# A change to a kernel

A Trainium2 kernel in raw Bass. Each change is traced through the code before it is run; then its result is given, and at the end why.

## The inputs

From the reference program:

~~~python
D_MODEL = 1024
BATCH = 1
SEQ = 256
DEPTH = 2
ATTN_HEADS = 8
HEAD_DIM = 64
ATTN_WIDTH = ATTN_HEADS * HEAD_DIM
LRU_BLOCKS = 8
LRU_BLOCK_W = 64
LRU_WIDTH = LRU_BLOCKS * LRU_BLOCK_W
MIX_WIDTH = ATTN_WIDTH + LRU_WIDTH
IN_COLS = 3 * ATTN_WIDTH + 2 * LRU_WIDTH
DILATED_PAIRS = ((128, 1), (512, 4), (2048, 16))
Q_BLOCK = 128
ROT_DIM = HEAD_DIM // 4
ROPE_THETA = 500000.0
ATTN_SCALE = 1.0 / math.sqrt(HEAD_DIM)
NEG_INF = -1e30
CONV_W = 4
LRU_C = 8.0
D_FF = 3584
N_EXPERTS = 8
TOP_K = 2
N_DENSE = (DEPTH + 1) // 2
N_MOE = DEPTH // 2
RMS_EPS = 1e-6
kernel_name = "hymba_dilated_rglru_moe_trunk"
_drawn_inputs = setup_inputs
def setup_inputs(seed: int = 0) -> dict:
    key = jax.random.key(seed)
    ks = jax.random.split(key, 26)
    f32 = jnp.float32
    def nrm(k, shape, fan_in):
        return jax.random.normal(k, shape, f32) * (fan_in ** -0.5)
    def gain(k, shape):
        return 1.0 + 0.02 * jax.random.normal(k, shape, f32)
    x = jax.random.normal(ks[0], (BATCH, SEQ, D_MODEL), f32)
    offset = jax.random.randint(ks[1], (BATCH, 1), 0, 4096, dtype=jnp.int32)
    positions = (offset + jnp.arange(SEQ, dtype=jnp.int32)[None, :]).astype(jnp.int32)
    u = jax.random.uniform(ks[2], (DEPTH, LRU_WIDTH), f32, 0.9, 0.999)
    a0 = u ** (1.0 / LRU_C)
    lru_lambda = jnp.log(a0) - jnp.log1p(-a0)
    return {
        "x": x,
        "positions": positions,
        "pre_mix_g": gain(ks[3], (DEPTH, D_MODEL)),
        "w_in": nrm(ks[4], (DEPTH, D_MODEL, IN_COLS), D_MODEL),
        "conv_w": nrm(ks[5], (DEPTH, CONV_W, LRU_WIDTH), CONV_W),
        "conv_b": 0.02 * jax.random.normal(ks[6], (DEPTH, LRU_WIDTH), f32),
        "w_rgate": nrm(ks[7], (DEPTH, LRU_BLOCKS, LRU_BLOCK_W, LRU_BLOCK_W), LRU_BLOCK_W),
        "b_rgate": 0.02 * jax.random.normal(ks[8], (DEPTH, LRU_WIDTH), f32),
        "w_igate": nrm(ks[9], (DEPTH, LRU_BLOCKS, LRU_BLOCK_W, LRU_BLOCK_W), LRU_BLOCK_W),
        "b_igate": 0.02 * jax.random.normal(ks[10], (DEPTH, LRU_WIDTH), f32),
        "lru_lambda": lru_lambda,
        "attn_out_g": gain(ks[11], (DEPTH, ATTN_WIDTH)),
        "lru_out_g": gain(ks[12], (DEPTH, LRU_WIDTH)),
        "w_out": nrm(ks[13], (DEPTH, MIX_WIDTH, D_MODEL), MIX_WIDTH),
        "post_mix_g": gain(ks[14], (DEPTH, D_MODEL)),
        "pre_ffn_g": gain(ks[15], (DEPTH, D_MODEL)),
        "post_ffn_g": gain(ks[16], (DEPTH, D_MODEL)),
        "dense_w_gate": nrm(ks[17], (N_DENSE, D_MODEL, D_FF), D_MODEL),
        "dense_w_up": nrm(ks[18], (N_DENSE, D_MODEL, D_FF), D_MODEL),
        "dense_w_down": nrm(ks[19], (N_DENSE, D_FF, D_MODEL), D_FF),
        "router_w": nrm(ks[20], (N_MOE, D_MODEL, N_EXPERTS), D_MODEL),
        "moe_w_gate": nrm(ks[21], (N_MOE, N_EXPERTS, D_MODEL, D_FF), D_MODEL),
        "moe_w_up": nrm(ks[22], (N_MOE, N_EXPERTS, D_MODEL, D_FF), D_MODEL),
        "moe_w_down": nrm(ks[23], (N_MOE, N_EXPERTS, D_FF, D_MODEL), D_FF),
    }
def setup_inputs(seed=0):
    import zlib
    import numpy as np
    out = dict(_drawn_inputs(seed))
    spreads = {}
    factors = {'b_rgate': 8.0, 'b_igate': 8.0}
    for name, (base, spread) in spreads.items():
        noise = np.random.default_rng([zlib.crc32(name.encode()), seed]).standard_normal(out[name].shape)
        drawn = base * np.exp(spread * noise) if base else spread * noise
        out[name] = __import__('jax').numpy.asarray(drawn.astype(out[name].dtype))
    for name, factor in factors.items():
        out[name] = (out[name] * factor).astype(out[name].dtype)
    return out
~~~

## The kernel

This version passes the check below. Parts that the changes do not touch are left out, as marked.

~~~python
from contextlib import ExitStack
import math
import numpy as np
import concourse.bass as bass
from concourse import mybir
F32 = mybir.dt.float32
F32R = mybir.dt.float32r
I32 = mybir.dt.int32
ALU = mybir.AluOpType
ACT = mybir.ActivationFunctionType
AX_X = mybir.AxisListType.X
P = 128
T = 256
TT = T // P
D = 1024
DK = D // P
LAYERS = 2
HEADS, DH = 8, 64
AW = HEADS * DH
LW = 512
LJ = LW // P
# ... lines 22 to 25 left out
EXPERTS = 8
EPS = 1e-6
# ... lines 28 to 32 left out
AHEAD = 7
FC = UCOLS // DK
NCH = FF // FC
FPC = FC // P
EC = 512
ENC = FF // EC
ETC = EC // P
C = 128
NCHUNK = -(-T // C)
NCAND = (NCHUNK - 1) * EXPERTS
# ... lines 43 to 49 stand in the diff
    for c in range(1, NCH):
        order += [("gate", c), ("up", c), ("down", c - 1)]
    return order + [("down", NCH - 1)]
# ... lines 53 to 62 left out
PRE = []
for _l in range(LAYERS):
    PRE += [("in", _l, i) for i in range(len(IN_ORDER))]
# ... lines 66 to 69 left out
assert NEU % RING == 0 and (2 * NEU) % AHEAD == 0
PRE_AT = {u: n for n, u in enumerate(PRE)}
PARAM_COLS = [("conv_w", LAYERS * LJ * TAPS),
              ("conv_b", LAYERS * LJ), ("b_rgate", LAYERS * LJ), ("b_igate", LAYERS * LJ),
              ("lru_lambda", LAYERS * LJ), ("lru_out_g", LAYERS * LJ),
              ("router_w", DK * EXPERTS)]
# ... lines 76 to 108 left out
PRE_MIX, ATTN, POST_MIX, PRE_FFN, POST_FFN = range(5)
STATS = [(0, PRE_MIX, _t) for _t in range(TT)]
for _l in range(LAYERS):
    STATS += [(_l, ATTN, _t) for _t in range(TT)]
    STATS += [(_l, w, _t) for _t in range(TT) for w in (POST_MIX, PRE_FFN)]
# ... lines 114 to 117 left out
def build(nc, x, positions, consts, params, gains, attn_gains, gate_blocks, in_units, out_units,
          dense_gate, dense_up, dense_down, moe_gate, moe_up, moe_down, out):
    with ExitStack() as ctx:
        def sb(name, shape, dt=F32):
            return ctx.enter_context(nc.sbuf_tensor(name, shape, dt))
        def sem(name):
            return ctx.enter_context(nc.semaphore(name))
# ... lines 125 to 133 left out
        qk = sb("qk", [P, TT, 2 * AW])
        lru_y = sb("lru_y", [P, LJ, T])
        lru_a = sb("lru_a", [P, LJ, T])
        lru_b = sb("lru_b", [P, LJ, T])
        lru_d = sb("lru_d", [P, LJ, T])
# ... lines 139 to 142 left out
        ones = sb("ones", [P, P])
# ... lines 144 to 158 left out
        msR = sb("msR", [P, TT])
        invR = sb("invR", [P, TT])
        scaleA = sb("scaleA", [P, LAYERS, TT])
        epsA = sb("epsA", [P, LAYERS, TT])
        epsR = sb("epsR", [P, LAYERS, TT])
# ... lines 164 to 206 left out
        psum = ctx.enter_context(nc.psum_tensor("psum", [P, 8, 512], F32))
        ps = [psum[:, i, :] for i in range(8)]
        COMB_BANKS = (2, 3, 6, 7)
        SCORE_BANKS = (0, 4)
# ... lines 211 to 227 left out
        half_done = sem("half_done")
# ... lines 229 to 232 left out
        norm_tr = sem("norm_tr")
        hT_hi_ready = sem("hT_hi_ready")
        hT_ready = sem("hT_ready")
        angles_ready = sem("angles_ready")
        cs_ready = sem("cs_ready")
# ... lines 238 to 242 left out
        gelu_ready = sem("gelu_ready")
# ... lines 244 to 248 left out
        rec_ready = sem("rec_ready")
        rec2_ready = sem("rec2_ready")
        ssR_ready = sem("ssR_ready")
        msR_ready = sem("msR_ready")
        epsR_ready = sem("epsR_ready")
        epsA_ready = sem("epsA_ready")
# ... lines 255 to 257 left out
        qk_evac = sem("qk_evac")
# ... lines 259 to 364 left out
        def _(pool):
            pool.wait_ge(std_ready, stat(0, PRE_FFN, TT - 1) + 1)
            pool.memset(flat(lru_g), 0.0).then_inc(rows_zero, 1)
            pool.wait_ge(std_ready, stat(1, PRE_FFN, TT - 1) + 1)
# ... lines 369 to 383 left out
        def _(pe):
            def product(dst, stationary, moving, start, stop):
                s_hi, s_lo = stationary
                m_hi, m_lo = moving
                pe.matmul(dst, s_hi, m_hi, start=start, stop=False)
                pe.matmul(dst, s_hi, m_lo, start=False, stop=False)
                return pe.matmul(dst, s_lo, m_hi, start=False, stop=stop)
            def warm(n, bank):
                for _ in range(n):
                    pe.matmul(ps[bank], ones[:, :], ones[:, :].unsqueeze(1).to_broadcast([P, 4, P]),
                              start=True, stop=True)
            def half_at(h):
                return w_hi[:, h % AHEAD, :], w_lo[:, h % AHEAD, :]
            def cols(w, lo, n, width):
                return lambda k: tuple(v[:, k * width + lo:k * width + lo + n] for v in w)
            def hT(k, a=0, b=T):
                return hT_hi[:, k, a:b], hT_lo[:, k, a:b]
            def turn_rows_of(n, tt):
                for half in range(2):
                    pe.wait_ge(hn_ready, 2 * (TT * n + tt) + half + 1)
                    for k in range(4):
                        kk = 4 * half + k
# ... lines 406 to 413 stand in the diff
                    pe.wait_ge(consts_loaded, 16)
# ... lines 415 to 430 stand in the diff
                        for k in range(4):
# ... lines 432 to 454 stand in the diff
                for j in range(LJ):
                    pe.wait_ge(conv_ready, LJ * layer + j + 1)
                    for g in range(2):
# ... lines 458 to 469 stand in the diff
                    for t in range(4):
                        for tt in range(TT):
                            mm = pe.transpose(ps[bank + t // 2][:, (t % 2) * T + tt * P:(t % 2) * T + tt * P + P],
                                              qk[:, tt, half * AW + t * P:half * AW + (t + 1) * P], ident)
                    mm.then_inc(qk_tr, 1)
                def values(n, at, s, tt):
                    if tt == 0:
                        pe.wait_ge(lo_ready, 2 * n + s + 1)
                    w = cols(half_at(2 * n + s), 0, FC, FC)
                    for k in range(4):
                        mm = product(ps[2 + tt][:, at * FC:(at + 1) * FC], hT(4 * s + k, tt * P, (tt + 1) * P), w(k),
                                     start=(s == 0 and k == 0), stop=(s == 1 and k == 3))
                    if tt == TT - 1:
# ... lines 483 to 499 stand in the diff
                    if h >= 2:
                        pe.wait_ge(masked_ready, HEADS * layer + h)
# ... lines 502 to 533 left out
                def project(n, s, k, tiles=range(TT)):
                    if 0 in tiles:
                        pe.wait_ge(lo_ready, 2 * n + s + 1)
                    for tt in tiles:
                        for half in range(2):
                            w = cols(half_at(2 * n + s), half * 512, 512, D)(0)
                            mm = product(ps[2 + 2 * tt + half], hT(k, tt * P, (tt + 1) * P), w,
                                         start=(k == LJ), stop=(k == LJ - 1))
                    if TT - 1 in tiles:
                        mm.then_inc(half_done, 1)
                    return mm
                def recurrent(p):
                    if p == 0:
# ... lines 547 to 552 stand in the diff
                    if h < HEADS and h % 2 == 0:
                        scores(h)
                    if h == 0:
# ... lines 556 to 559 left out
                    if h >= 4:
                        recurrent(h - 4)
                    if h >= 2:
# ... lines 563 to 568 stand in the diff
                warm(2, 1)
                def turn_out(tt):
                    pe.wait_ge(on_ready, TT * layer + tt + 1)
# ... lines 572 to 583 left out
            def last_two(n):
                def piece(back, s, tt):
# ... lines 586 to 591 left out
                    for half in range(2):
                        w = cols(half_at(h), half * 512, 512, D)(0)
                        mm = product(ps[2 + 2 * tt + half], a, w, start=False, stop=(back == 0 and s == 1))
# ... lines 595 to 597 left out
                piece(1, 0, 1).then_inc(half_done, 1)
                piece(0, 0, 0)
                piece(0, 1, 0).then_inc(tile0_done, 1)
                piece(1, 1, 1).then_inc(half_done, 1)
                piece(0, 0, 1).then_inc(half_done, 1)
                piece(0, 1, 1).then_inc(half_done, 1)
            def dense():
                norm_transposes(0, PRE_FFN)
                for n, (kind, c) in enumerate(DENSE_UNITS):
                    n += PRE_AT[("gate", 0, 0)]
                    bank = 6 if kind == "up" else 0
# ... lines 609 to 619 left out
                    for s in range(2):
                        if (kind, c) == ("gate", 0):
                            norm_wait(0, PRE_FFN, s)
                        pe.wait_ge(lo_ready, 2 * n + s + 1)
                        if kind == "down":
                            f = FPC * (c % 2) + s
                            for tt in range(TT):
                                a = (act_hi[:, f, tt * P:(tt + 1) * P], act_lo[:, f, tt * P:(tt + 1) * P])
                                for half in range(2):
                                    w = cols(half_at(2 * n + s), half * 512, 512, D)(0)
                                    mm = product(ps[2 + 2 * tt + half], a, w, start=(c == 0 and s == 0),
# ... lines 631 to 640 left out
                        mm.then_inc(half_done, 1)
# ... lines 642 to 645 left out
            for k in range(DK):
                if k % 4 == 0:
                    norm_wait(1, PRE_FFN, k // 4)
# ... lines 649 to 661 left out
            pe.matmul(ps[4][:, 2 * EXPERTS:4 * EXPERTS], ones[:, :], both, start=True, stop=True).then_inc(slots_mm, 1)
# ... lines 663 to 681 left out
            def expert_item(item, final):
# ... lines 683 to 687 left out
                for n, (kind, c, i) in enumerate(EXPERT_UNITS):
# ... lines 689 to 705 left out
                    if final and (kind, c, i) == ("down", ENC - 1, 1):
# ... lines 707 to 715 left out
                        mm.then_inc(half_done, 2)
                        continue
                    for s in range(2):
# ... lines 719 to 727 left out
                        else:
                            w = cols(half_at(h), 0, EC, EC)
                            for k in range(2):
                                kk = 4 * i + 2 * s + k
                                mm = product(ps[2 * (c % 2) + (kind == "up")], hT(kk, 0, C), w(k),
                                             start=(kk == 0), stop=(kk == DK - 1))
                        mm.then_inc(half_done, 1)
# ... lines 735 to 746 left out
        def _(act):
# ... lines 748 to 767 left out
            def split_hi(h, item=None):
                n = h // 2
                loaded, done = 16 * (n // RING + 1), h - AHEAD + 1
                if item is not None:
# ... lines 772 to 774 left out
                if h >= AHEAD:
                    act.wait_ge(half_done, done)
                act.activation(w_hi[:, h % AHEAD, :], ring[:, n % RING, (h % 2) * HCOLS:(h % 2 + 1) * HCOLS],
                               ACT.Copy).then_inc(hi_ready, 1)
            def keep_up(units, halves=AHEAD):
                while split_next[0] < 2 * units + halves:
                    split_hi(split_next[0])
                    split_next[0] += 1
            def sumsq(r, rows, scale=1.0 / D, floor=None):
                if r >= 1:
                    act.wait_ge(sumsq_ready, r)
                act.activation(junk[:, 0:rows.free_size()], rows, ACT.Square,
                               accum_out=ssq[:, r:r + 1]).then_inc(sumsq_ready, 1)
                act.wait_ge(sumsq_ready, r + 1)
                act.activation(std[:, r:r + 1], ssq[:, r:r + 1], ACT.Sqrt, scale=scale,
                               bias=eps[:, :] if floor is None else floor).then_inc(std_ready, 1)
            def load_sqrt():
                act.activation(table[:, :], eps[:, :], ACT.Sqrt)
            def sumsq_x(n, tt):
# ... lines 794 to 797 left out
                sumsq(stat(n // 2, PRE_FFN if n % 2 else PRE_MIX, tt), xs[:, tt, :])
            def tokens_of(tt):
                return psum[:, 2 + 2 * tt:4 + 2 * tt, :].rearrange("p a b -> p (a b)")
# ... lines 801 to 806 left out
            def norm_site(n, layer, which, tile1_halves):
                floors = [epsR[:, layer, tt:tt + 1] if which == POST_MIX else None for tt in range(TT)]
                load_sqrt()
                act.wait_ge(tile0_done, n)
# ... lines 811 to 816 stand in the diff
                norm_hi(n, 0)
                sumsq_x(n, 1)
                norm_hi(n, 1)
            def small_functions():
                act.wait_ge(params_loaded, 16)
                a, b = PAR["router_w"]
                act.activation(rw_hi[:, :, :], par[:, a:b].rearrange("p (k e) -> p k e", k=DK),
                               ACT.Copy).then_inc(rw_hi_ready, 1)
                act.wait_ge(angles_ready, 1)
                act.activation(cs[:, :, :, :], small[:, 2:4, :, :], ACT.Sin).then_inc(cs_ready, 1)
# ... lines 827 to 829 left out
            def mixer(layer):
                first = PRE_AT[("in", layer, 0)]
# ... lines 832 to 836 left out
                    norm_hi(0, 1)
                keep_up(first)
# ... lines 839 to 856 stand in the diff
                    bank = ps[j]
                    act.activation(lru_a[:, j, :], bank[:, 0:T], ACT.Sigmoid, bias=pc("b_rgate", layer * LJ + j))
                    act.activation(lru_b[:, j, :], bank[:, T:2 * T], ACT.Sigmoid,
                                   bias=pc("b_igate", layer * LJ + j)).then_inc(sigmoids, 1)
                act.wait_ge(sigmoids, LJ * (layer + 1))
                for j in range(LJ):
                    act.activation(lru_d[:, j, :], lru_a[:, j, :], ACT.Exp,
                                   scale=sp[:, 2, layer * LJ + j:layer * LJ + j + 1]).then_inc(decay_ready, 1)
                act.wait_ge(decay_ready, LJ * (layer + 1))
# ... lines 866 to 879 stand in the diff
                        act.activation(hi[:, 2 * half:2 * half + 2, :], ps[b].rearrange("p (a t) -> p a t", a=2),
                                       ACT.Copy).then_inc(qkT_hi_ready, 1)
                def values_out(half):
                    act.wait_ge(half_done, 2 * (first + 9 + half))
# ... lines 884 to 889 stand in the diff
                    act.wait_ge(masked_ready, HEADS * layer + h + 1)
                    if h >= 2:
# ... lines 892 to 896 left out
                    if h == 1:
                        keep_up(first + 8, AHEAD + 1)
                        values_out(1)
                        for j in range(LJ):
                            ins = act.activation(hT_hi[:, LJ + j, :], lru_y[:, j, :], ACT.Identity,
# ... lines 902 to 905 left out
                    if h == 4:
                        keep_up(first + 9, AHEAD + 1)
# ... lines 908 to 910 left out
                act.wait_ge(epsA_ready, layer + 1)
                for tt in range(TT):
                    act.wait_ge(o_ready, TT * layer + tt + 1)
                    sumsq(stat(layer, ATTN, tt), o_at[:, tt, :], scaleA[:, layer, tt:tt + 1], epsA[:, layer, tt:tt + 1])
# ... lines 915 to 922 left out
                norm_site(2 * layer + 1, layer, POST_MIX, 2 * (first + 14))
# ... lines 924 to 929 left out
            n0 = PRE_AT[("gate", 0, 0)]
            for n, (kind, c) in enumerate(DENSE_UNITS):
# ... lines 932 to 937 left out
                if kind == "gate":
                    act.wait_ge(half_done, 2 * (n0 + n + 1))
                    if c >= 1:
                        act.wait_ge(silu_ready, c)
                    act.activation(gate_sum, psum[:, 0:2, T:2 * T], ACT.Copy).then_inc(gate_copied, 1)
                if kind == "up":
                    act.wait_ge(half_done, 2 * (n0 + n + 1))
                    act.activation(prod[:, c % 2, :].rearrange("p (f t) -> p f t", f=FPC), psum[:, 6:8, T:2 * T],
# ... lines 946 to 948 left out
                elif n + 2 == len(DENSE_UNITS):
                    keep_up(n0 + n, AHEAD + 1)
# ... lines 951 to 971 left out
            def expert_item(item, final):
# ... lines 973 to 976 left out
                for n, (kind, c, i) in enumerate(EXPERT_UNITS):
                    if kind == "up" and i == 1:
                        act.wait_ge(half_done, item * (2 * NEU) + 2 * (NPRE + n + 1))
# ... lines 980 to 992 left out
                    if (kind, c, i) == ("down", ENC - 1, 1):
# ... lines 994 to 996 left out
                        else:
                            act.wait_ge(half_done, item * (2 * NEU) + 2 * (NPRE + NEU))
# ... lines 999 to 1015 left out
        def _(dve):
            links = [0]
            def link(ins):
                links[0] += 1
                ins.then_inc(dve_chain, 1)
                dve.wait_ge(dve_chain, links[0])
            split_next = [0]
            def split_lo(h, item=None):
                ready = h + 1 if item is None else item * (2 * NEU) + (h + 1)
                dve.wait_ge(hi_ready, ready)
                dve.tensor_tensor(w_lo[:, h % AHEAD, :],
                                  ring[:, (h // 2) % RING, (h % 2) * HCOLS:(h % 2 + 1) * HCOLS],
                                  w_hi[:, h % AHEAD, :].bitcast(F32), ALU.subtract).then_inc(lo_ready, 1)
            def keep_up(units, halves=AHEAD):
                while split_next[0] < 2 * units + halves:
                    split_lo(split_next[0])
                    split_next[0] += 1
            def minus(dst, value, hi):
                return dve.tensor_tensor(dst, value, hi.bitcast(F32), ALU.subtract)
            dve.memset(eps[:, :], EPS).then_inc(cleared, 1)
            dve.memset(ones[:, :], 1.0).then_inc(cleared, 1)
            dve.memset(blocks[:, :, :, :], 0.0).then_inc(cleared, 1)
            link(dve.memset(u_pad[:, :, 0:TAPS - 1], 0.0))
            def angles():
# ... lines 1040 to 1051 left out
                for c in (c1, c2, c3):
                    link(dve.scalar_tensor_tensor(out=small[:, 0, :, :], in0=small[:, 1, :, :], scalar=-c,
                                                  in1=small[:, 0, :, :], op0=ALU.mult, op1=ALU.add))
                lim = 3.1415925
                link(dve.tensor_scalar(small[:, 2, :, :], small[:, 0, :, :], -lim, lim, ALU.max, ALU.min))
                link(dve.tensor_scalar(small[:, 0, :, :], small[:, 0, :, :], math.pi / 2, None, ALU.add))
                link(dve.tensor_scalar(small[:, 1, :, :], small[:, 0, :, :], math.pi, -2 * math.pi, ALU.is_gt, ALU.mult))
                link(dve.tensor_tensor(small[:, 0, :, :], small[:, 0, :, :], small[:, 1, :, :], ALU.add))
                dve.tensor_scalar(small[:, 3, :, :], small[:, 0, :, :], -lim, lim, ALU.max,
                                  ALU.min).then_inc(angles_ready, 1)
            def router_lo():
                dve.wait_ge(rw_hi_ready, 1)
                a, b = PAR["router_w"]
                minus(rw_lo[:, :, :], par[:, a:b].rearrange("p (k e) -> p k e", k=DK), rw_hi[:, :, :])
# ... lines 1066 to 1071 left out
            def softplus():
                dve.wait_ge(explam_ready, 2)
                link(dve.tensor_scalar(sp[:, 0, :], sp[:, 1, :], 2.0, None, ALU.add))
                link(dve.reciprocal(sp[:, 0, :], sp[:, 0, :]))
# ... lines 1076 to 1078 left out
                for m in (15, 13, 11, 9, 7, 5, 3):
                    link(dve.scalar_tensor_tensor(out=sp[:, 2, :], in0=sp[:, 2, :], scalar=1.0 / m, in1=sp[:, 1, :],
                                                  op0=ALU.add, op1=ALU.mult))
                link(dve.scalar_tensor_tensor(out=sp[:, 2, :], in0=sp[:, 2, :], scalar=1.0, in1=sp[:, 0, :],
                                              op0=ALU.add, op1=ALU.mult))
                link(dve.tensor_scalar(sp[:, 1, :], lam, -1.0, 0.0, ALU.mult, ALU.max))
                link(dve.tensor_scalar(sp[:, 1, :], sp[:, 1, :], 4.0, None, ALU.mult))
                link(dve.scalar_tensor_tensor(out=sp[:, 3, :], in0=sp[:, 2, :], scalar=8.0, in1=sp[:, 1, :],
                                              op0=ALU.mult, op1=ALU.add))
                dve.tensor_scalar(sp[:, 2, :], sp[:, 3, :], -2.0, None, ALU.mult).then_inc(sp_ready, 1)
            def factor(r):
                dve.wait_ge(std_ready, r + 1)
                link(dve.reciprocal(rstd[:, r:r + 1], std[:, r:r + 1]))
            def normalise(n, tt):
                r = stat(n // 2, PRE_FFN if n % 2 else PRE_MIX, tt)
# ... lines 1094 to 1107 left out
            def weighted(layer, which, tt):
                if tt == 0:
                    dve.wait_ge(gain_loaded, 16 * (2 * layer + (which == POST_FFN) + 1))
                dve.wait_ge(sumsq_ready, stat(layer, which, tt) + 1)
                link(dve.tensor_tensor(hn[:, tt, :], from_banks(tt), gain[:, 1, :], ALU.mult))
            def update(layer, which, tt):
                r = stat(layer, which, tt)
                factor(r)
                dve.scalar_tensor_tensor(out=xs[:, tt, :], in0=hn[:, tt, :], scalar=rstd[:, r:r + 1],
                                         in1=xs[:, tt, :], op0=ALU.mult, op1=ALU.add).then_inc(x_updated, 1)
# ... lines 1118 to 1123 stand in the diff
                norm_lo(n, 0)
                normalise(n, 1)
                norm_lo(n, 1)
            def from_banks(tt):
                return psum[:, 2 + 2 * tt:4 + 2 * tt, :].rearrange("p a b -> p (a b)")
            def rotate(layer, half, tt):
                heads = qk[:, tt, half * AW:(half + 1) * AW].rearrange("p (h d) -> p h d", d=DH)
                rot = rot_at[:, tt, :, :, :]
                t1, t2 = heads[:, :, 0:HALF], heads[:, :, HALF:ROT]
                sin = cs[:, 0, tt, :].unsqueeze(1).to_broadcast([P, HEADS, HALF])
                cos = cs[:, 1, tt, :].unsqueeze(1).to_broadcast([P, HEADS, HALF])
                if half + tt > 0:
                    dve.wait_ge(rot_ready, TT * (2 * layer + half) + tt)
                dve.tensor_tensor(rot[:, 0, :, :], t1, cos, ALU.mult)
                dve.tensor_tensor(rot[:, 1, :, :], t2, sin, ALU.mult)
                dve.tensor_tensor(rot[:, 2, :, :], t2, cos, ALU.mult)
                link(dve.tensor_tensor(rot[:, 3, :, :], t1, sin, ALU.mult))
                dve.tensor_tensor(t1, rot[:, 0, :, :], rot[:, 1, :, :], ALU.subtract)
                dve.tensor_tensor(t2, rot[:, 2, :, :], rot[:, 3, :, :], ALU.add).then_inc(rot_ready, 1)
            def mixer(layer):
                first = PRE_AT[("in", layer, 0)]
# ... lines 1145 to 1152 left out
                    angles()
                keep_up(first)
# ... lines 1155 to 1160 stand in the diff
                    link(dve.tensor_scalar(lru_y[:, j, :], u_pad[:, j, 0:T], w[0], pc("conv_b", layer * LJ + j),
                                           ALU.mult, ALU.add))
                    for t in range(1, TAPS):
                        ins = dve.scalar_tensor_tensor(out=lru_y[:, j, :], in0=u_pad[:, j, t:t + T], scalar=w[t],
                                                       in1=lru_y[:, j, :], op0=ALU.mult, op1=ALU.add)
                        if t < TAPS - 1:
# ... lines 1167 to 1192 stand in the diff
                    ins = dve.tensor_tensor_scan(lru_a[:, j, :], lru_d[:, j, :], lru_b[:, j, :], 0.0,
                                                 ALU.mult, ALU.add)
# ... lines 1195 to 1219 stand in the diff
                        dve.wait_ge(probs_ready, HEADS * layer + h - 1)
                    bank = ps[SCORE_BANKS[h % 2]]
                    for tt, c, of_mask in ((0, slice(0, P), cc("mask", P, T)), (1, slice(P, 3 * P), cc("mask"))):
                        ins = dve.tensor_tensor_reduce(masked[:, h % 2, c], bank[:, c], of_mask, -SCALE, -3 * SCALE * NEG,
                                                       ALU.add, ALU.min, negmax[:, h % 2, tt:tt + 1])
# ... lines 1225 to 1229 left out
                    dve.tensor_copy(probsT[:, h % 2, :], ps[1][:, 0:3 * P]).then_inc(probsT_ready, 1)
                for h in range(HEADS + 1):
# ... lines 1232 to 1237 stand in the diff
                    if h >= 1:
                        turned(h - 1)
                    if h == 2:
                        dve.wait_ge(mixR_hi, layer + 1)
                        for j in range(LJ):
                            ins = dve.scalar_tensor_tensor(out=hT_lo[:, LJ + j, :], in0=lru_y[:, j, :],
# ... lines 1244 to 1246 left out
                        ins.then_inc(mixR_ready, 1)
                    if h == 3:
# ... lines 1249 to 1254 stand in the diff
                        keep_up(first + 10)
                dve.wait_ge(probs_ready, HEADS * (layer + 1))
                link(dve.reciprocal(rden[:, :, :], den[:, :, :]))
# ... lines 1258 to 1276 left out
                norm_site(2 * layer + 1, layer, POST_MIX)
# ... lines 1278 to 1281 left out
            n0 = PRE_AT[("gate", 0, 0)]
            for n, (kind, c) in enumerate(DENSE_UNITS):
                if kind == "gate":
                    dve.wait_ge(gate_copied, c + 1)
                    dve.tensor_tensor(gate_sum, gate_sum, psum[:, 0:2, 0:T], ALU.add).then_inc(gate_summed, 1)
                if kind == "up":
                    two = [v[:, c % 2, :].rearrange("p (f t) -> p f t", f=FPC) for v in (prod, silu)]
                    dve.wait_ge(up_copied, c + 1)
                    link(dve.tensor_tensor(two[0], two[0], psum[:, 6:8, 0:T], ALU.add))
# ... lines 1291 to 1294 left out
                elif n + 2 == len(DENSE_UNITS):
                    keep_up(n0 + n, AHEAD + 1)
# ... lines 1297 to 1321 left out
            dve.tensor_tensor(mask_te[:, :, :], lg[:, 1, :, :], lg[:, 3, :, :], ALU.add).then_inc(mask_ready, 1)
# ... lines 1323 to 1379 left out
            def expert_item(item, final):
# ... lines 1381 to 1384 left out
                for n, (kind, c, i) in enumerate(EXPERT_UNITS):
# ... lines 1386 to 1399 left out
                    if final and (kind, c, i) == ("down", ENC - 1, 1):
                        dve.wait_ge(half_done, item * (2 * NEU) + 2 * (NPRE + NEU))
# ... lines 1402 to 1414 left out
            def paired(tt):
                dve.wait_ge(y_gathered[tt], 16 * 2)
                link(dve.tensor_scalar(qk[:, tt, :], qk[:, tt, :], pair_gate[:, 0, tt:tt + 1], None, ALU.mult))
                dve.scalar_tensor_tensor(out=qk[:, tt, :], in0=hn[:, tt, :], scalar=pair_gate[:, 1, tt:tt + 1],
                                         in1=qk[:, tt, :], op0=ALU.mult, op1=ALU.add).then_inc(y_ready, 1)
# ... lines 1420 to 1424 left out
            for o, bank in enumerate(COMB_BANKS):
# ... lines 1426 to 1428 left out
                dve.tensor_tensor(dst, dst, ps[bank], ALU.add).then_inc(comb_added, 1)
# ... lines 1430 to 1432 left out
            for tt in range(TT):
                r = stat(1, POST_FFN, tt)
                factor(r)
                for d in (slice(0, 512), slice(512, D)):
                    dve.scalar_tensor_tensor(out=xs[:, tt, d], in0=hn[:, tt, d], scalar=rstd[:, r:r + 1],
                                             in1=xs[:, tt, d], op0=ALU.mult, op1=ALU.add).then_inc(out_ready, 1)
def kernel(**inputs):
# ... lines 1440 to 1449 left out
    def columns_in_units(w):
        n, _, cols = w.shape
# ... lines 1452 to 1455 left out
    def columns_in_half_units(w):
        n, _, cols = w.shape
# ... lines 1458 to 1460 left out
    halves = np.concatenate([q_cols[0], k_cols[0], q_cols[1], k_cols[1]])
# ... lines 1462 to 1489 left out
~~~

## The check

Each version is built for the chip and then run in the instruction-level simulator with its race detector on. The run must end, and the outputs must be finite and agree with the reference within bounds. A version can fail by a data race, a semaphore race, a deadlock, NaN or inf, wrong values, a read of memory that it has not written, or a refusal by the build. The simulator fills memory that was never written with NaN and refuses most reads of bytes that still belong to an earlier tile.

## Change 1, to the kernel above

~~~diff
--- before.py
+++ after.py
@@ -43,7 +43,7 @@
 NEXTRA = (2 * T - 1) // C
 NITEM = EXPERTS + NEXTRA
 assert NCHUNK == 2
-IN_ORDER = [6, 7, 8, 9, 0, 1, 2, 3, 4, 5]
+IN_ORDER = [0, 1, 6, 7, 8, 9, 2, 3, 4, 5]
 OUT_ORDER = [2, 3, 0, 1]
 def dense_units():
     order = [("gate", 0), ("up", 0)]
@@ -406,8 +406,7 @@
                         mm = pe.transpose(ps[2 * tt + half][:, k * P:(k + 1) * P],
                                           hn[:, tt, kk * P:(kk + 1) * P], ident)
                     mm.then_inc(norm_tr, 1)
-            def norm_transposes(layer, which):
-                n = 2 * layer + (which == PRE_FFN)
+            def norm_head(n):
                 if n == 0:
                     pe.wait_ge(cleared, 2)
                     warm(5, 6)
@@ -415,16 +414,16 @@
                 else:
                     warm(3, 6)
                 turn_rows_of(n, 0)
-                if n > 0:
-                    warm(4, 7)
+            def norm_transposes(layer, which):
+                n = 2 * layer + (which == PRE_FFN)
+                norm_head(n)
+                warm(4, 7)
                 turn_rows_of(n, 1)
-                warm(1 + (n == 0), 7)
+                warm(1, 7)
             def norm_wait(layer, which, half, tt=TT - 1):
                 pe.wait_ge(hT_ready, 4 * (2 * layer + (which == PRE_FFN)) + 2 * tt + half + 1)
-            def channels(n, bank, layer=None):
+            def channels(n, bank):
                 for s in range(2):
-                    if layer is not None:
-                        norm_wait(layer, PRE_MIX, s)
                     pe.wait_ge(lo_ready, 2 * n + s + 1)
                     for j in range(2):
                         w = cols(half_at(2 * n + s), j * P, P, FC)
@@ -432,23 +431,38 @@
                             mm = product(ps[bank + j][:, 0:T], w(k), hT(4 * s + k),
                                          start=(s == 0 and k == 0), stop=(s == 1 and k == 3))
                     mm.then_inc(half_done, 1)
-            def tokens(n, bank, i, halves=(0, 1)):
-                for s in halves:
+            def tokens(n, bank, i, s, tiles=range(TT)):
+                if 0 in tiles:
                     pe.wait_ge(lo_ready, 2 * n + s + 1)
-                    w = cols(half_at(2 * n + s), 0, EC, EC)
-                    for tt in range(TT):
-                        for k in range(2):
-                            kk = 4 * i + 2 * s + k
-                            mm = product(ps[bank + tt], hT(kk, tt * P, (tt + 1) * P), w(k),
-                                         start=(kk == 0), stop=(kk == DK - 1))
+                w = cols(half_at(2 * n + s), 0, EC, EC)
+                for tt in tiles:
+                    for k in range(2):
+                        kk = 4 * i + 2 * s + k
+                        mm = product(ps[bank + tt], hT(kk, tt * P, (tt + 1) * P), w(k),
+                                     start=(kk == 0), stop=(kk == DK - 1))
+                if TT - 1 in tiles:
                     mm.then_inc(half_done, 1)
             def mixer(layer):
                 first = PRE_AT[("in", layer, 0)]
-                norm_transposes(layer, PRE_MIX)
-                channels(first, 0, layer)
-                channels(first + 1, 2)
-                channels(first + 2, 4)
-                channels(first + 3, 6)
+                norm_head(2 * layer)
+                if layer == 0:
+                    turn_rows_of(0, 1)
+                    warm(2, 1)
+                for i in range(2):
+                    norm_wait(layer, PRE_MIX, i, 0)
+                    for s in range(2):
+                        if layer > 0 and i == 1 and s == 1:
+                            turn_rows_of(2 * layer, 1)
+                        tokens(first + i, 6, i, s, (0,))
+                for i in range(2):
+                    norm_wait(layer, PRE_MIX, i, 1)
+                    for s in range(2):
+                        tokens(first + i, 6, i, s, (1,))
+                channels(first + 2, 0)
+                channels(first + 3, 2)
+                channels(first + 4, 4)
+                pe.wait_ge(qk_evac, 2 * layer + 1)
+                channels(first + 5, 6)
                 pe.wait_ge(u_evac, 2 * (layer + 1))
                 for h in range(2):
                     pe.wait_ge(blocks_loaded[h], 16 * (layer + 1))
@@ -458,12 +472,10 @@
                         mm = pe.matmul(ps[j][:, g * T:(g + 1) * T], blocks[:, g, j, :], lru_y[:, j, :],
                                        start=True, stop=True)
                     mm.then_inc(gates_mm, 1)
-                pe.wait_ge(gelu_ready, 2 * layer + 1)
-                for i in range(2):
-                    tokens(first + 4 + i, 4, i)
                 pe.wait_ge(gelu_ready, 2 * (layer + 1))
                 for i in range(2):
-                    tokens(first + 6 + i, 6, i)
+                    for s in range(2):
+                        tokens(first + 6 + i, 6, i, s)
                 def turn_heads(half, bank):
                     pe.wait_ge(rot_ready, TT * (2 * layer + half + 1))
                     pe.wait_ge(qk_evac, 2 * layer + half + 1)
@@ -483,17 +495,16 @@
                         mm.then_inc(half_done, 1)
                 pe.wait_ge(sigmoids, LJ * (layer + 1))
                 turn_heads(0, 0)
-                pe.wait_ge(rec2_ready, layer + 1)
-                pe.wait_ge(qk_evac, 2 * layer + 1)
-                for tt in range(TT):
-                    for j in range(LJ):
-                        mm = pe.matmul(ps[4][:, tt * EXPERTS:(tt + 1) * EXPERTS], lru_d[:, j, tt * P:(tt + 1) * P],
-                                       ones[:, 0:EXPERTS], start=(j == 0), stop=(j == LJ - 1))
-                mm.then_inc(ssR_ready, 1)
                 for p in range(4):
                     values(first + 8, 0, p // 2, p % 2)
-                pe.wait_ge(msR_ready, layer + 1)
                 turn_heads(1, 6)
+                def squares():
+                    pe.wait_ge(rec2_ready, layer + 1)
+                    for tt in range(TT):
+                        for j in range(LJ):
+                            mm = pe.matmul(ps[5][:, tt * EXPERTS:(tt + 1) * EXPERTS], lru_b[:, j, tt * P:(tt + 1) * P],
+                                           ones[:, 0:EXPERTS], start=(j == 0), stop=(j == LJ - 1))
+                    mm.then_inc(ssR_ready, 1)
                 def scores(h):
                     if h % 4 == 0:
                         pe.wait_ge(qkT_ready, 4 * layer + h // 2 + 2)
@@ -547,6 +558,7 @@
                         pe.wait_ge(mixR_ready, layer + 1)
                     if p == LJ:
                         pe.wait_ge(masked_ready, HEADS * (layer + 1))
+                        pe.wait_ge(msR_ready, layer + 1)
                     i = p % LJ
                     project(first + 10 + i // 2, i % 2, LJ + i, (p // LJ,))
                 for h in range(HEADS + 2):
@@ -563,6 +575,8 @@
                         weigh(h - 2)
                     if h == 3:
                         warm(1, 5)
+                    if h == 4:
+                        squares()
                     if 1 <= h <= HEADS:
                         turn(h - 1)
                 recurrent(6)
@@ -811,6 +825,8 @@
                 if which == POST_MIX:
                     act.wait_ge(epsR_ready, layer + 1)
                 sumsq(stat(layer, which, 0), tokens_of(0), floor=floors[0])
+                if which == POST_MIX:
+                    keep_up(PRE_AT["in", layer, 0] + 12, AHEAD + 1)
                 sumsq_x(n, 0)
                 act.wait_ge(half_done, tile1_halves)
                 sumsq(stat(layer, which, 1), tokens_of(1), floor=floors[1])
@@ -839,18 +855,21 @@
                 if layer == 0:
                     small_functions()
                 load_layer(layer)
+                keep_up(first + 1)
+                keep_up(first + 2)
                 for i in range(2):
-                    act.wait_ge(half_done, 2 * (first + i + 1))
+                    act.wait_ge(half_done, 2 * (first + i + 3))
                     act.activation(u_pad[:, 2 * i:2 * i + 2, TAPS - 1:], psum[:, 2 * i:2 * i + 2, 0:T],
                                    ACT.Copy).then_inc(u_evac, 1)
-                    keep_up(first + i + 1)
+                    keep_up(first + i + 3)
                 if layer == 1:
                     act.wait_ge(y_stored, 32)
                 for i in range(2):
-                    act.wait_ge(half_done, 2 * (first + i + 3))
+                    act.wait_ge(half_done, 2 * (first + i + 5))
                     act.activation(lru_g[:, 2 * i:2 * i + 2, :], psum[:, 4 + 2 * i:6 + 2 * i, 0:T],
                                    ACT.Gelu_apprx_tanh).then_inc(gelu_ready, 1)
-                    keep_up(first + i + 3)
+                    if i == 0:
+                        keep_up(first + 5)
                 act.wait_ge(sp_ready, 1)
                 for j in range(LJ):
                     act.wait_ge(gates_mm, LJ * layer + j + 1)
@@ -866,14 +885,10 @@
                 for j in range(LJ):
                     act.activation(lru_a[:, j, :], lru_a[:, j, :], ACT.Tanh,
                                    scale=sp[:, 3, layer * LJ + j:layer * LJ + j + 1]).then_inc(tanh_ready, 1)
-                keep_up(first + 5)
                 act.wait_ge(tanh_ready, LJ * (layer + 1))
                 act.activation(lru_a[:, :, :], lru_a[:, :, :], ACT.Sqrt).then_inc(sqrt_ready, 1)
                 keep_up(first + 6)
-                act.wait_ge(rec_ready, layer + 1)
-                act.activation(lru_d[:, :, :], lru_y[:, :, :], ACT.Square).then_inc(rec2_ready, 1)
                 keep_up(first + 7)
-                keep_up(first + 8)
                 def heads_hi(half, bank):
                     act.wait_ge(qk_tr, 2 * layer + half + 1)
                     for hi, b in ((q_hi, bank), (k_hi, bank + 1)):
@@ -884,6 +899,9 @@
                     d = slice(half * FC, (half + 1) * FC)
                     act.activation(v_at[:, :, d], psum[:, 2:4, d], ACT.Copy).then_inc(v_evac, 1)
                 heads_hi(0, 0)
+                act.wait_ge(rec_ready, layer + 1)
+                act.activation(lru_b[:, :, :], lru_y[:, :, :], ACT.Square).then_inc(rec2_ready, 1)
+                keep_up(first + 8)
                 values_out(0)
                 heads_hi(1, 6)
                 for h in range(HEADS):
@@ -1118,6 +1136,8 @@
             def norm_site(n, layer, which):
                 weighted(layer, which, 0)
                 update(layer, which, 0)
+                if which == POST_MIX:
+                    keep_up(PRE_AT["in", layer, 0] + 12, AHEAD + 1)
                 normalise(n, 0)
                 weighted(layer, which, 1)
                 update(layer, which, 1)
@@ -1155,6 +1175,13 @@
                 if layer == 0:
                     router_lo()
                     softplus()
+                def heads_in(half):
+                    dve.wait_ge(half_done, 2 * (first + 2 + 6 * half))
+                    dve.tensor_copy(qk[:, :, half * AW:(half + 1) * AW], psum[:, 6:8, :]).then_inc(qk_evac, 1)
+                    dve.wait_ge(qk_evac, 2 * layer + half + 1)
+                keep_up(first + 1)
+                heads_in(0)
+                keep_up(first + 2)
                 for j in range(LJ):
                     dve.wait_ge(u_evac, 2 * layer + j // 2 + 1)
                     w = [pc("conv_w", (layer * LJ + j) * TAPS + t) for t in range(TAPS)]
@@ -1167,26 +1194,23 @@
                             link(ins)
                     ins.then_inc(conv_ready, 1)
                     if j % 2 == 1:
-                        keep_up(first + j // 2 + 1)
-                keep_up(first + 3)
-                keep_up(first + 4)
+                        keep_up(first + j // 2 + 3)
+                keep_up(first + 5)
+                if layer == 0:
+                    dve.wait_ge(cs_ready, 1)
+                for tt in range(TT):
+                    rotate(layer, 0, tt)
                 dve.wait_ge(sigmoids, LJ * (layer + 1))
                 link(dve.tensor_tensor(lru_b[:, :, :], lru_b[:, :, :], lru_y[:, :, :], ALU.mult))
                 dve.wait_ge(decay_ready, LJ * (layer + 1))
                 link(dve.scalar_tensor_tensor(out=flat(lru_b), in0=flat(lru_d), scalar=1.0, in1=flat(lru_b),
                                               op0=ALU.add, op1=ALU.mult))
-                keep_up(first + 5)
-                def heads_in(half):
-                    dve.wait_ge(half_done, 2 * (first + 6 + 2 * half))
-                    dve.tensor_copy(qk[:, :, half * AW:(half + 1) * AW],
-                                    psum[:, 4 + 2 * half:6 + 2 * half, :]).then_inc(qk_evac, 1)
-                    dve.wait_ge(qk_evac, 2 * layer + half + 1)
+                keep_up(first + 6)
                 def heads_lo(half, bank):
                     for i, (hi, lo, b) in enumerate(((q_hi, q_lo, bank), (k_hi, k_lo, bank + 1))):
                         t = slice(2 * half, 2 * half + 2)
                         dve.wait_ge(qkT_hi_ready, 4 * layer + 2 * half + i + 1)
                         minus(lo[half], ps[b].rearrange("p (a t) -> p a t", a=2), hi[:, t, :]).then_inc(qkT_ready, 1)
-                heads_in(0)
                 dve.wait_ge(sqrt_ready, layer + 1)
                 link(dve.tensor_tensor(lru_b[:, :, :], lru_b[:, :, :], lru_a[:, :, :], ALU.mult))
                 for j in range(LJ):
@@ -1195,25 +1219,20 @@
                 link(ins)
                 dve.wait_ge(gelu_ready, 2 * (layer + 1))
                 dve.tensor_tensor(lru_y[:, :, :], lru_a[:, :, :], lru_g[:, :, :], ALU.mult).then_inc(rec_ready, 1)
-                if layer == 0:
-                    dve.wait_ge(cs_ready, 1)
-                for tt in range(TT):
-                    rotate(layer, 0, tt)
-                keep_up(first + 6)
-                keep_up(first + 7)
+                heads_lo(0, 0)
                 heads_in(1)
-                heads_lo(0, 0)
-                dve.wait_ge(ssR_ready, layer + 1)
-                sums = ps[4][:, 0:TT * EXPERTS].rearrange("p (t e) -> p t e", t=TT)
-                dve.tensor_scalar(msR[:, :], sums[:, :, 0], 1.0 / LW, EPS, ALU.mult, ALU.add).then_inc(msR_ready, 1)
-                dve.wait_ge(msR_ready, layer + 1)
-                dve.tensor_scalar(epsR[:, layer, :], msR[:, :], EPS, None, ALU.mult).then_inc(epsR_ready, 1)
-                link(dve.reciprocal(invR[:, :], msR[:, :]))
-                dve.tensor_scalar(scaleA[:, layer, :], invR[:, :], 1.0 / AW, None, ALU.mult)
-                dve.tensor_scalar(epsA[:, layer, :], invR[:, :], EPS, None, ALU.mult).then_inc(epsA_ready, 1)
                 for tt in range(TT):
                     rotate(layer, 1, tt)
-                keep_up(first + 8)
+                keep_up(first + 7)
+                def norm_of_recurrence():
+                    dve.wait_ge(ssR_ready, layer + 1)
+                    sums = ps[5][:, 0:TT * EXPERTS].rearrange("p (t e) -> p t e", t=TT)
+                    dve.tensor_scalar(msR[:, :], sums[:, :, 0], 1.0 / LW, EPS, ALU.mult, ALU.add).then_inc(msR_ready, 1)
+                    dve.wait_ge(msR_ready, layer + 1)
+                    dve.tensor_scalar(epsR[:, layer, :], msR[:, :], EPS, None, ALU.mult).then_inc(epsR_ready, 1)
+                    link(dve.reciprocal(invR[:, :], msR[:, :]))
+                    dve.tensor_scalar(scaleA[:, layer, :], invR[:, :], 1.0 / AW, None, ALU.mult)
+                    dve.tensor_scalar(epsA[:, layer, :], invR[:, :], EPS, None, ALU.mult).then_inc(epsA_ready, 1)
                 def mask_head(h):
                     dve.wait_ge(scores_ready, HEADS * layer + h + 1)
                     if h >= 2:
@@ -1232,6 +1251,8 @@
                     if h < HEADS and h % 2 == 0:
                         mask_head(h)
                         mask_head(h + 1)
+                    if h == 0:
+                        keep_up(first + 8)
                     if h == 1:
                         dve.wait_ge(half_done, 2 * (first + 9) + 1)
                         heads_lo(1, 6)
@@ -1249,6 +1270,7 @@
                         keep_up(first + 8, AHEAD + 1)
                     if h == 4:
                         keep_up(first + 9)
+                        norm_of_recurrence()
                     if h == 5:
                         keep_up(first + 9, AHEAD + 1)
                     if h == 6:
~~~

### Trace

1. Hunks, in order.
 - IN_ORDER: q/k half 0 becomes positions 0,1; u 2,3; gelu 4,5; q/k half 1 6,7; values 8,9.
 - `norm_head` is split from `norm_transposes`; warm banks 6, 7.
 - `channels` loses its norm wait; `tokens` takes one s and a tile list.
 - PE mixer: tokens on banks 6,7 by tile, `warm(2, 1)`, channels on banks 0 to 7, `qk_evac` wait; the `gelu_ready` 2L+1 wait goes.
 - `squares` moves to h == 4, bank 5, reading `lru_b`; `recurrent` gains `msR_ready`.
 - ACT and DVE: new `keep_up` calls in `norm_site`, moved waits and splits, `Square` into `lru_b`, earlier `heads_in(0)` and `rotate`, later `norm_of_recurrence`.

2. Unit order. `tokens` takes kk = 4i+2s+k, so i=0 covers rows 0..3 and i=1 rows 4..7. Units 0,1 sit at first+0,1; `channels` runs at first+2..5, `tokens` at first+6,7, `values` at first+8,9. `heads_in(half)` waits `2 * (first + 2 + 6 * half)`: 2first+4, then 2first+16. These agree with the new list. The host packing is left out; the list is its evident key.

3. Tokens per tile. `norm_wait(layer, PRE_MIX, i, 0)` asks 4n+1, 4n+2, and tile 1 asks 4n+3, 4n+4. Tile 0 visits four halves without incrementing; tile 1 visits them again and increments `half_done` to 2first+4. Four of seven slots are held. A slot is refilled only at `half_done` >= h-6, so half 2first+7 waits for 2first+1, which is raised after tile 1 of half 2first. Accumulation starts at kk==0 and stops at 7 in each bank; the layer-1 transposes between go to banks 2,3, not 6.

4. Can layer 1 stick before `turn_rows_of(2, 1)`? Three halves must have `lo_ready` first. At `n + 2 == len(DENSE_UNITS)` both splitters reach 2(n0+n)+8 = 2first+4 halves, so halves 2first..2first+3 are split before the norm. DVE's `normalise(n, 1)` follows `norm_lo(n, 0)`, which needs only tile 0's transposes. No cycle.

5. Layer 0's `warm(2, 1)` overwrites bank 1, where `turn_rows_of` left tile 0, half 1 (`ps[2 * tt + half]`). Could ACT or DVE still be reading it? PE has passed `hn_ready` 3 and 4 in `turn_rows_of(0, 1)`. In the printed `norm_site`, `norm_lo(n, 0)` precedes `normalise(n, 1)` on DVE, and `norm_lo` follows the hi part. If layer 0 uses that order, the reads are before the increment PE waited for, VectorE being strict FIFO as the Trainium skill's PSUM page says. Layer 0's own DVE lines (1145 to 1152) are left out, so this remains the least certain access, without a printed fault.

6. Banks of the channels. Banks 0..3 held transposes; tile 1's `norm_wait` with half 1 requires the last `norm_lo`. Banks 4,5 in layer 1 held `tokens_of(1)`, read before tile 1's `hn_ready`. Banks 6,7 are guarded by `pe.wait_ge(qk_evac, 2 * layer + 1)`. Gates on banks 0..3 follow `u_evac` 2(L+1). The second tokens pair on 6,7 follows `gelu_ready` 2(L+1). The removed `gelu_ready` 2L+1 guarded tokens on bank 4, now gone.

7. Split supply, halves relative to 2first. `keep_up(first)` splits 0..6; +1 reaches 8, +2 10, +3 12, +4 14, +5 16, +6 18, +7 20. Channels +3 use 6,7; +4 use 8,9; +5 use 10,11. Half 11 comes from `keep_up(first+3)`, which ACT does after `half_done` 6, before unit +5 is needed. DVE does it at j == 1 after conv. Tokens +6,+7 use 12..15, covered by DVE `keep_up(first + 5)`. Values +8 use 16,17, covered by +6; values +9 use 18,19, covered by +7 before the head loop. Moving DVE's `keep_up(first + 8)` to h == 0 therefore starves nothing.

8. ACT against DVE. ACT's `keep_up(first + 7)` needs `half_done` 14, tokens +6, which need only gelu and splits through 13. `heads_hi(0, 0)` needs `qk_tr`, PE needs `rot_ready`, and DVE's `rotate(layer, 0, tt)` precedes the sigmoid wait. ACT then waits `rec_ready`, which DVE posts before `heads_lo(0, 0)`. DVE then waits `qkT_hi_ready`, already queued on ACT. `turn_heads(1, 6)` waits `rot_ready` and `qk_evac` from DVE's `heads_in(1)` and rotate. The chain ends.

9. `Square` into `lru_b`: DVE's scan reads it before `rec_ready`, and `act.wait_ge(rec_ready, layer + 1)` orders the write. PE reads after `rec2_ready`. Layer 1's Sigmoid writes it again behind `epsA_ready`, hence behind `ssR_ready`. Aliases of `rot_at` and `masked` lie in omitted lines and are not assumed.

10. Bank 5. Gelu's read ended before `gelu_ready`. `warm(1, 5)` at h == 3 already destroys its contents, so no live head result sits there then. `squares` writes 16 columns at h == 4. DVE reads them after `ssR_ready`. `recurrent(4)` at h == 8 is the first project into banks 4,5, and now waits `msR_ready`. DVE at h == 4 first does `turned(3)`; PE emits `turn(3)` just after `squares`; no inversion. `epsA_ready` is awaited by ACT only after its head loop.

11. `norm_site` `keep_up(first+12, AHEAD+1)`: last half 2first+31 requires `half_done` 2first+25. In the mixer, tile 1's first `project` after `tile0_done` completes half 2first+24 and gives exactly that, without waiting for the norm. In layer 1 this reaches four halves beyond the 28 of that layer, into the first expert's stream; the later splitter lines are left out, but the continuing numbering `2 * (NPRE + n + 1)` fits, and four is fewer than AHEAD's seven. DVE does its matching call after `update`, whose std comes from ACT's earlier sumsq. No wait returns to itself.

12. Weighing: every printed slot, bank and semaphore count closes. The riskiest new access is `warm(2, 1)` on bank 1, closed by `pe.wait_ge(hn_ready, ...)` if layer 0 follows the printed norm order; next is bank 5, closed by the new `msR_ready` wait. The forecast is a pass, with a data race the main alternative.

Verdict before the run: it passes the check (chance of passing: 77 in 100).

### Result

The version failed with a data race.

~~~text
PsumBankConflict: PSUM bank conflict (core 0): PE WRITE(psum) and the earlier Activation READ(psum) both use PSUM bank 1, partitions 0-31, and nothing orders them: the earlier instruction is Activation instruction #7 and engine PE is only synchronized with Activation instructions through #5.
Prior Instruction I-5565 : ACT Activation wait:S[norm_tr]>=2 out=[dt.float32r@hT_both_set+2048:[[4096, 128], [512, 4], [1, 128]]] in=[dt.float32@psum_set+512:[[4096, 128], [1, 512]], 0, 1, 0] func=ActivationFunctionType.Copy  update:S[hT_hi_ready]++1
Current Instruction I-955 :  PE Matmult out=[dt.float32@psum_set+512:[[4096, 128], [1, 512]]] in=[dt.float32@ones_set:[[128, 128], [0, 4], [1, 128]], dt.float32@ones_set:[[128, 128], [1, 128]]] start_tensor_calc=True stop_tensor_calc=True tile_size=(128, 128) tile_position=(0, 0) 
~~~

## Trying a fix

Step 5 names this access: the PE write is `warm(2, 1)`, the Activation read is #7, released by `norm_tr` >= 2, while PE knows only #5. Its assumed DVE order likely fails in layer 0. The warm-up needs a bank without foreign readers; bank 7 serves, without another wait.

~~~diff
--- before.py
+++ after.py
@@ -448,5 +448,5 @@
                 if layer == 0:
                     turn_rows_of(0, 1)
-                    warm(2, 1)
+                    warm(2, 7)
                 for i in range(2):
                     norm_wait(layer, PRE_MIX, i, 0)
~~~

In layer 0 the old kernel already warmed on bank 7 after its transposes, and the first `tokens` product on it starts a fresh group with kk == 0, so no reader or sum is touched. Only TensorE uses the bank there, and no count moves. The risk is a second fault hidden behind this early stop, chiefly an alias of `lru_b` or `rot_at` in left-out lines, or the later squares on bank 5. A pass remains likely. Chance of passing: 80 in 100.

The patched version passed the check.

The pass confirms that moving the two warm matmuls off bank 1 removes the conflict; it was not run on a chip. The patch cures the fault, adds no wait and gives up nothing of the change, since the filler stays in place. That the DVE order fails in layer 0 is a guess at left-out lines; the run shows only that the Copy was not covered. No other printed place needs mending.

## Why change 1 failed

The Trainium skill's PSUM page gives the rule: TensorE writing and ScalarE reading one bank and quadrant need ordering. Before the change the PE's fillers there used banks 6 and 7, and banks 0 to 3 were first rewritten behind `norm_wait`. On a chip nothing arbitrates: an overlap raises `PSUM_COLLISION` with wrong reads, and a warm that lands first replaces the transposed rows with sums of ones.

The trace in hindsight. Step 5 went wrong. It asked the right question of `warm(2, 1)`, then borrowed the order of `norm_site`, where `norm_lo(n, 0)` stands before `normalise(n, 1)`, so that `hn_ready` 3 and 4 would imply the reads were done. Layer 0's input norm is not a `norm_site` call: it sits in `mixer`, where ACT's tail `norm_hi(0, 1)` is printed separately.

The printed PE code already showed the weakness: no `hT_ready` wait stands between the tile 0 transposes and the warm. The loop just below does wait, with `norm_wait(layer, PRE_MIX, i, 0)`, before it uses the tile; at i = 1 that asks for `hT_ready` >= 2, which would have covered the evacuation but comes after the warm. Step 12 repeated the error by naming `pe.wait_ge(hn_ready, ...)` as the closing line. The patched version needs no such wait, because its filler no longer lands on the transposes' banks.

To carry over. When a filler matmul is added or moved to another PSUM bank, list who last used that bank and find, on the PE before the filler, a wait that can pass only after the reader has finished, whether on the reader's own semaphore or through another engine that waited for it. A wait for the next tile's input does not show that the previous tile was evacuated unless the producer's printed order for that layer says so.
